# Attention phase: engine for the softmax normalisation, and which quads of the fourth V projection use the seven-product form

A Trainium2 kernel in Tile, reviewed for correctness before it was run.

## The reference

~~~python
import math
import jax, jax.numpy as jnp
from jax import lax
import numpy as np
D_MODEL = 2048
BATCH = 1
SEQ = 256
DEPTH = 2
POOL_WINDOWS = (2, 4, 8, 16)
N_POOL_GROUPS = len(POOL_WINDOWS)
POOL_GROUP_DIM = D_MODEL // N_POOL_GROUPS
HEAD_DIM = 128
N_HEADS = D_MODEL // HEAD_DIM
DILATED_BRANCHES = ((128, 1), (512, 4), (2048, 16))
ATTN_BLOCK = 128
D_FF = 128 * ((8 * D_MODEL // 3 + 127) // 128)
CONV_WIDTH = 3
N_A_LAYERS = DEPTH // 2
N_B_LAYERS = DEPTH - N_A_LAYERS
DEEPNORM_ALPHA = (2.0 * DEPTH) ** 0.25
DEEPNORM_BETA = (8.0 * DEPTH) ** -0.25
LN_EPS = 1e-5
NEG_INF = -1e30
kernel_name = "yoco_pool_dilated_attn_convffn_deepnorm"
def layer_norm(x, g, b):
    xf = x.astype(jnp.float32)
    mu = jnp.mean(xf, axis=-1, keepdims=True)
    var = jnp.mean(jnp.square(xf - mu), axis=-1, keepdims=True)
    y = (xf - mu) * lax.rsqrt(var + LN_EPS) * g.astype(jnp.float32) + b.astype(jnp.float32)
    return y.astype(x.dtype)
def pool_mixer(h, w_in, w_grp, scale, w_out):
    B_, S, D = h.shape
    p = (h @ w_in).reshape(B_, S, N_POOL_GROUPS, POOL_GROUP_DIM).astype(jnp.float32)
    cs = jnp.cumsum(p, axis=1)
    t = jnp.arange(S)
    outs = []
    for g, w in enumerate(POOL_WINDOWS):
        c = cs[:, :, g]
        lag = jnp.pad(c[:, :S - w], ((0, 0), (w, 0), (0, 0)))
        cnt = jnp.minimum(t + 1, w).astype(jnp.float32)[None, :, None]
        outs.append((c - lag) / cnt - p[:, :, g])
    pooled = jnp.stack(outs, axis=2).astype(h.dtype)
    mixed = jnp.einsum('bsgc,gcd->bsgd', pooled, w_grp).reshape(B_, S, D) * scale
    return mixed @ w_out
def _dilated_branch(q, k, v, window, dilation):
    B_, S, H, Dh = q.shape
    L = S // dilation
    wr = window // dilation
    assert wr <= ATTN_BLOCK
    N = B_ * dilation
    def to_res(a):
        return a.reshape(B_, L, dilation, H, Dh).transpose(0, 2, 3, 1, 4).reshape(N, H, L, Dh)
    nb = -(-L // ATTN_BLOCK)
    Lp = nb * ATTN_BLOCK
    qr = jnp.pad(to_res(q), ((0, 0), (0, 0), (0, Lp - L), (0, 0)))
    kr = jnp.pad(to_res(k), ((0, 0), (0, 0), (ATTN_BLOCK, Lp - L), (0, 0)))
    vr = jnp.pad(to_res(v), ((0, 0), (0, 0), (ATTN_BLOCK, Lp - L), (0, 0)))
    qb = qr.reshape(N, H, nb, ATTN_BLOCK, Dh)
    kb = kr.reshape(N, H, nb + 1, ATTN_BLOCK, Dh)
    vb = vr.reshape(N, H, nb + 1, ATTN_BLOCK, Dh)
    kw = jnp.concatenate([kb[:, :, :-1], kb[:, :, 1:]], axis=3)
    vw = jnp.concatenate([vb[:, :, :-1], vb[:, :, 1:]], axis=3)
    s = jnp.einsum('nhbqd,nhbkd->nhbqk', qb, kw).astype(jnp.float32) * (1.0 / math.sqrt(Dh))
    qi = jnp.arange(ATTN_BLOCK)[:, None]
    kj = jnp.arange(2 * ATTN_BLOCK)[None, :]
    dist = ATTN_BLOCK + qi - kj
    band = (dist >= 0) & (dist <= wr)
    key_pos = jnp.arange(nb)[:, None, None] * ATTN_BLOCK - ATTN_BLOCK + kj[None]
    mask = band[None] & (key_pos >= 0)
    s = jnp.where(mask, s, NEG_INF)
    m = jnp.max(s, axis=-1, keepdims=True)
    pr = jnp.exp(s - m)
    den = jnp.sum(pr, axis=-1)
    o = jnp.einsum('nhbqk,nhbkd->nhbqd', pr, vw.astype(jnp.float32)) / den[..., None]
    lse = m[..., 0] + jnp.log(den)
    o = o.reshape(N, H, Lp, Dh)[:, :, :L].reshape(B_, dilation, H, L, Dh)
    o = o.transpose(0, 3, 1, 2, 4).reshape(B_, S, H, Dh)
    lse = lse.reshape(N, H, Lp)[:, :, :L].reshape(B_, dilation, H, L)
    lse = lse.transpose(0, 3, 1, 2).reshape(B_, S, H)
    return o, lse
def dilated_attention(h, k, v, w_q, w_o):
    B_, S, _ = h.shape
    q = (h @ w_q).reshape(B_, S, N_HEADS, HEAD_DIM)
    outs, lses = [], []
    for window, dil in DILATED_BRANCHES:
        o, lse = _dilated_branch(q, k, v, window, dil)
        outs.append(o)
        lses.append(lse)
    wts = jax.nn.softmax(jnp.stack(lses, axis=0), axis=0)
    o = jnp.sum(wts[..., None] * jnp.stack(outs, axis=0), axis=0)
    return o.reshape(B_, S, D_MODEL).astype(h.dtype) @ w_o
def conv_ffn(h, w_up, conv_w, conv_b, w_down):
    S = h.shape[1]
    u = h @ w_up
    up = jnp.pad(u, ((0, 0), (CONV_WIDTH - 1, 0), (0, 0)))
    c = conv_b + up[:, 0:S] * conv_w[0]
    for j in range(1, CONV_WIDTH):
        c = c + up[:, j:j + S] * conv_w[j]
    gate, val = jnp.split(c, 2, axis=-1)
    return (jax.nn.silu(gate) * val) @ w_down
def setup_inputs(seed: int = 0) -> dict:
    key = jax.random.key(seed)
    ks = jax.random.split(key, 20)
    f32 = jnp.float32
    D, G, C, F = D_MODEL, N_POOL_GROUPS, POOL_GROUP_DIM, D_FF
    def nrm(k, shape, scale):
        return jax.random.normal(k, shape, f32) * scale
    return {
        "x": nrm(ks[0], (BATCH, SEQ, D), 1.0),
        "pool_w_in": nrm(ks[1], (N_A_LAYERS, D, D), D ** -0.5),
        "pool_w_grp": nrm(ks[2], (N_A_LAYERS, G, C, C), C ** -0.5),
        "pool_scale": 1.0 + nrm(ks[3], (N_A_LAYERS, D), 0.1),
        "pool_w_out": nrm(ks[4], (N_A_LAYERS, D, D), D ** -0.5 * DEEPNORM_BETA),
        "attn_w_q": nrm(ks[5], (N_B_LAYERS, D, D), D ** -0.5),
        "attn_w_o": nrm(ks[6], (N_B_LAYERS, D, D), D ** -0.5 * DEEPNORM_BETA),
        "shared_w_k": nrm(ks[7], (D, D), D ** -0.5),
        "shared_w_v": nrm(ks[8], (D, D), D ** -0.5 * DEEPNORM_BETA),
        "ffn_w_up": nrm(ks[9], (DEPTH, D, 2 * F), D ** -0.5 * DEEPNORM_BETA),
        "ffn_conv_w": nrm(ks[10], (DEPTH, CONV_WIDTH, 2 * F), CONV_WIDTH ** -0.5),
        "ffn_conv_b": nrm(ks[11], (DEPTH, 2 * F), 0.02),
        "ffn_w_down": nrm(ks[12], (DEPTH, F, D), F ** -0.5 * DEEPNORM_BETA),
        "ln1_g": 1.0 + nrm(ks[13], (DEPTH, D), 0.02),
        "ln1_b": nrm(ks[14], (DEPTH, D), 0.02),
        "ln2_g": 1.0 + nrm(ks[15], (DEPTH, D), 0.02),
        "ln2_b": nrm(ks[16], (DEPTH, D), 0.02),
    }
def reference(x, pool_w_in, pool_w_grp, pool_scale, pool_w_out, attn_w_q, attn_w_o,
              shared_w_k, shared_w_v, ffn_w_up, ffn_conv_w, ffn_conv_b, ffn_w_down,
              ln1_g, ln1_b, ln2_g, ln2_b):
    B_, S, _ = x.shape
    h = x
    k_shared = None
    v_shared = None
    for i in range(DEPTH):
        if i < N_A_LAYERS:
            mix = pool_mixer(h, pool_w_in[i], pool_w_grp[i], pool_scale[i], pool_w_out[i])
        else:
            if i == N_A_LAYERS:
                k_shared = (h @ shared_w_k).reshape(B_, S, N_HEADS, HEAD_DIM)
                v_shared = (h @ shared_w_v).reshape(B_, S, N_HEADS, HEAD_DIM)
            j = i - N_A_LAYERS
            mix = dilated_attention(h, k_shared, v_shared, attn_w_q[j], attn_w_o[j])
        h = layer_norm(DEEPNORM_ALPHA * h + mix, ln1_g[i], ln1_b[i])
        ff = conv_ffn(h, ffn_w_up[i], ffn_conv_w[i], ffn_conv_b[i], ffn_w_down[i])
        h = layer_norm(DEEPNORM_ALPHA * h + ff, ln2_g[i], ln2_b[i])
    return h
_drawn_inputs = setup_inputs
def setup_inputs(seed=0):
    import zlib
    import numpy as np
    out = dict(_drawn_inputs(seed))
    spreads = {}
    factors = {'ffn_conv_b': 8.0}
    for name, (base, spread) in spreads.items():
        noise = np.random.default_rng([zlib.crc32(name.encode()), seed]).standard_normal(out[name].shape)
        drawn = base * np.exp(spread * noise) if base else spread * noise
        out[name] = __import__('jax').numpy.asarray(drawn.astype(out[name].dtype))
    for name, factor in factors.items():
        out[name] = (out[name] * factor).astype(out[name].dtype)
    return out
~~~

## The kernel before

This version passed the check below.

Parts that the change does not touch are left out, as marked.

~~~python
import math
from contextlib import ExitStack
import concourse.bass as bass
import concourse.tile as tile
from concourse import mybir
from concourse._compat import with_exitstack
from concourse.masks import make_identity
F32 = mybir.dt.float32
F32R = mybir.dt.float32r
I32 = mybir.dt.int32
AF = mybir.ActivationFunctionType
OP = mybir.AluOpType
AX = mybir.AxisListType
D = 2048
T = 256
P = 128
NQ = 4
FF = 5504
NF = FF // P
ALPHA = 4.0 ** 0.25
EPS = 1e-5
SP_AHEAD = 3
WARM = 5
WARM2 = 2
LD_AHEAD = 5
NEG = -1e30
@with_exitstack
def trunk(ctx: ExitStack, tc: tile.TileContext, x, pool_w_in, pool_w_grp, pool_scale, pool_w_out,
# ... lines 29 to 31 left out
    V, A, PE = nc.vector, nc.scalar, nc.tensor
    ctx.enter_context(tc.manual_schedule())
    const = ctx.enter_context(tc.tile_pool(name="const", bufs=1))
    rawp = ctx.enter_context(tc.tile_pool(name="rawp", bufs=3))
    wp = ctx.enter_context(tc.tile_pool(name="wp", bufs=SP_AHEAD + 1))
    xcp = ctx.enter_context(tc.tile_pool(name="xcp", bufs=7))
    hp = ctx.enter_context(tc.tile_pool(name="hp", bufs=5))
    lnp = ctx.enter_context(tc.tile_pool(name="lnp", bufs=1))
    psp = ctx.enter_context(tc.tile_pool(name="psp", bufs=4, space=bass.MemoryType.PSUM))
    def pair(nm):
        return psp.tile([P, 2, 512], F32, name=nm, tag="ps")
# ... lines 43 to 64 left out
    def do_load(i, part=None):
# ... lines 66 to 69 left out
        if i not in raw:
            raw[i] = rawp.tile([P, nk, n], F32, name=f"raw{i}", tag="raw")
# ... lines 72 to 82 left out
    def opened_halves(i, r):
        shape = [P, r.shape[1], r.shape[2]]
        wh[i] = wp.tile(shape, F32R, name=f"wh{i}", tag="wh")
        wl[i] = wp.tile(shape, F32R, name=f"wl{i}", tag="wl")
# ... lines 87 to 90 left out
    def split_sums(i, kind):
        h = wh[i] = wp.tile([P, 4, 512], F32R, name=f"wh{i}", tag="wh")
        l = wl[i] = wp.tile([P, 4, 512], F32R, name=f"wl{i}", tag="wl")
# ... lines 94 to 139 left out
    XW = T + 2
# ... lines 141 to 164 left out
    def group(w, r0s, c0, ncol, xqs, post, mode="ab", mids=()):
        ps = []
        for j, (r0, nr) in enumerate(r0s):
            last = j == len(r0s) - 1
            units.append((w[r0:r0 + nr, c0:c0 + ncol],
                          mm_quad(xqs[j], ps, j == 0, last, mode, mids[j] if j < len(mids) else None),
                          (lambda: post(ps)) if last else None))
    def group_tm(w, r0s, c0, ncol, xqs, post, apart=False, seven=(), early=None):
        ps, held = [], []
        def leave():
            early(*ps[2:4])
        def opened():
            t = pair("t")
            ps.append(t[:, 0, :])
            if not apart:
                ps.append(t[:, 1, :])
            if seven:
                t = pair("s")
                ps.extend([t[:, 0, :], t[:, 1, :]])
        opening, closing = (min(seven), max(seven)) if seven else (None, None)
        def mk_seven(kind, j):
            fst, fin, op, cl = j == 0, j == len(r0s) - 1, j == opening, j == closing
            def go(h, l):
                if kind == "a" and fst:
                    opened()
                x, sums = xqs[j](), seven[j]()
                def a(k, t):
                    return lambda hl, kk: x[:, k + 2 * kk, hl, t * P:t * P + P]
# ... lines 193 to 236 left out
        def done():
            if not apart:
                post(0, ps[0])
                if len(seven) < len(r0s):
                    post(1, ps[1])
                else:
# ... lines 243 to 245 left out
        for j, (r0, nr) in enumerate(r0s):
            src = w[r0:r0 + nr, c0:c0 + ncol]
            if j in seven:
                end = None if j < closing else leave if j < len(r0s) - 1 else lambda: (leave(), done())
                units.append((src, mk_seven("a", j), None, "a"))
# ... lines 251 to 253 left out
    def w4(nm):
        return lnp.tile([P, 4, T], F32, name=nm, tag="w4")
    def quad_tile(nm):
        return xcp.tile([P, 4, 2, XW], F32R, name=nm, tag="xc")
# ... lines 258 to 265 left out
    H, XC, XP, ST = {}, {}, {}, {}
    vec, cvec, gbx = [], [], {}
    ident = const.tile([P, P], F32, name="ident")
    ones4 = const.tile([P, P], F32R, name="ones4")
    onesr = const.tile([P, P], F32R, name="onesr")
    epst = const.tile([P, 1], F32, name="epst")
    inv = const.tile([P, 1, 16], F32, name="inv")
    cnt = const.tile([P, 3, P], F32, name="cnt")
    negm = const.tile([P, 3, P], F32, name="negm")
    xsrcs = [lambda j=j: XC[j] for j in range(4)]
    psrcs = [lambda j=j: XP[j] for j in range(4)]
    def resid_last(c, first, lay, which, after):
        def post(ps):
            for m, n, p in pairs(ps):
                y = H[c][:, m:m + n, :]
                if first and c == 0:
                    V.scalar_tensor_tensor(y, y, ALPHA, p[:, :, :T], op0=OP.mult, op1=OP.add)
                else:
                    V.tensor_tensor(y, y, p[:, :, :T], OP.add)
# ... lines 285 to 301 left out
    def square(q, m):
        if m == 0:
            ST["sq"] = lnp.tile([P, 4, T], F32, name="sq", tag="sq")
        A.activation(ST["sq"][:, m:m + 2], H[q][:, m:m + 2], AF.Square)
    def fold(src, acc, nm, dt=F32):
        t2, t1 = ST["w4"][:, 0:2, :], ST["w4"][:, 2, :]
        V.tensor_tensor(t2, src[:, 0:2, :], src[:, 2:4, :], OP.add)
        if acc is None:
            t1 = lnp.tile([P, T], dt, name=nm, tag=nm[0])
# ... lines 311 to 322 left out
    def shift(s, first, lay, which):
# ... lines 324 to 327 left out
        else:
            cs = pools["ffn"].tile([P, 2, T], F32, name="cs", tag="xs", bufs=1)[:, 0:1, :]
        A.activation(cs[:, 0, :], ps[:, :T], AF.Copy, scale=-1.0)
        cb = cs.to_broadcast([P, 4, T])
        ST["S"] = ST["Q"] = None
# ... lines 333 to 344 left out
        def pre(q):
            V.scalar_tensor_tensor(H[q], H[q], ALPHA, cb, op0=OP.mult, op1=OP.add)
        def less(q):
            nc.gpsimd.dma_start(H[q], cb, accum_op=OP.add)
# ... lines 349 to 353 left out
    def xp(q, lay, which, between=None):
# ... lines 355 to 357 left out
        for m in range(4):
            A.activation(t[:, m, 0, :T], H[q][:, m, :], AF.Copy, scale=g[m])
        A.copy(t[:, :, :, T:], gbx[lay, which][:, 4 * q:4 * q + 4].bitcast(F32))
        for m in range(4):
            V.scalar_tensor_tensor(t[:, m, 1, :T], H[q][:, m, :], g[m], t[:, m, 0, :T].bitcast(F32),
                                   op0=OP.mult, op1=OP.subtract)
            if m == 0 and between is not None:
                between()
    def halve_sums():
        ST["sums"] = z = lnp.tile([P, 2, 2, T], F32R, name="sums", tag="sq")
# ... lines 368 to 371 left out
    def chain(ps, lay, which, after):
# ... lines 373 to 378 left out
        rm = lnp.tile([P, 4, T], F32, name="rm", tag="sq")
# ... lines 380 to 384 left out
        V.reciprocal(rs, var)
        V.tensor_tensor(mr, ps[:, :T], rs, OP.mult)
        mb, rb = rm[:, 1:2, :].to_broadcast([P, 4, T]), rm[:, 0:1, :].to_broadcast([P, 4, T])
        g0 = 32 * which
        def norm(q):
            V.tensor_tensor(H[q], H[q], rb, OP.mult)
            V.tensor_tensor(H[q], H[q], mb, OP.subtract)
        def affine(q):
            XC[q] = quad_tile("xc")
            for m in range(4):
                j = 4 * q + m
                A.activation(H[q][:, m, :], H[q][:, m, :], AF.Identity,
                             scale=vec[lay][:, g0 + j:g0 + j + 1], bias=vec[lay][:, g0 + 16 + j:g0 + 17 + j])
            A.copy(XC[q][:, :, 0, :T], H[q])
        def lo(q):
# ... lines 400 to 410 left out
    def norm_evac(ps, nb, dst):
        wgb = lnp.tile([P, 4, 2], F32, name="wgb", tag="wgb", bufs=2)
        for m, n, p in pairs(ps, nb):
            A.copy(wgb[:, m:m + n, :], p[:, :n, T:XW])
        for m0, n, p in pairs(ps, nb):
            V.tensor_tensor(dst(slice(m0, m0 + n)), p[:, :n, :T], ST["rs"].to_broadcast([P, n, T]), OP.mult)
            for m in range(m0, m0 + n):
                t = dst(m)
                V.scalar_tensor_tensor(t, ST["mr"], wgb[:, m, 0:1], t, op0=OP.mult, op1=OP.subtract)
                A.activation(t, t, AF.Identity, scale=-1.0, bias=wgb[:, m, 1:2])
    def turns(mark, n, nb):
        a, b = units[mark:mark + n], units[mark + n:mark + n + nb]
# ... lines 423 to 427 left out
    PADW = 16
    pooled_q, mixed_q = {}, {}
    def pool_post(g):
        def post(ps):
# ... lines 432 to 440 left out
            while sh < w:
                nxt = pp.tile([P, 4, PADW + T], F32, name="sw", tag="sw", bufs=2)
                V.tensor_tensor(nxt[:, :, lo + sh:], cur[:, :, lo + sh:], cur[:, :, lo:PADW + T - sh], OP.add)
                cur, lo, sh = nxt, lo + sh, 2 * sh
            po = pp.tile([P, 4, PADW + T], F32, name="po", tag="sw", bufs=2)[:, :, :T]
            n = w - 1
            e = pp.tile([P, 4, 16], F32, name="edge", tag="edge", bufs=2)
            V.tensor_tensor(e[:, :, :n], cur[:, :, PADW:PADW + n], inv[:, :, :n].to_broadcast([P, 4, n]), OP.mult)
            V.tensor_tensor(po[:, :, :n], e[:, :, :n], p[:, :, PADW:PADW + n], OP.subtract)
            V.scalar_tensor_tensor(po[:, :, n:], cur[:, :, PADW + n:], 1.0 / w, p[:, :, PADW + n:],
                                   op0=OP.mult, op1=OP.subtract)
            def two():
                pooled_q[g] = quad_tile("pooled")
# ... lines 454 to 456 left out
    def grp_post(g):
        def post(ps):
            mixed_q[g] = t = quad_tile("mixed")
            for m in range(4):
                sc = vec[0][:, 64 + 4 * g + m:65 + 4 * g + m]
                A.activation(t[:, m, 0, :T], ps[m][:, :T], AF.Copy, scale=sc)
                V.scalar_tensor_tensor(t[:, m, 1, :T], ps[m][:, :T], sc, t[:, m, 0, :T].bitcast(F32),
                                       op0=OP.mult, op1=OP.subtract)
        return post
    XIN = {}
    def x_quad(q, halves=(0, 1)):
        xin = XIN
        if halves[0] == 0:
            H[q] = hp.tile([P, 4, T], F32, name="h", tag="h")
# ... lines 471 to 554 left out
    def ffn(lay):
# ... lines 556 to 566 left out
        def pads():
            u = pools["ffn"].tile([P, 4, 2 + T], F32, name="u", tag="t4")
# ... lines 569 to 580 left out
        def conv(u, blk0, nb, then, quick=False):
            cv = cvec[lay]
            c = pools["ffn"].tile([P, 4, T], F32, name="c", tag="t4")
            for m in range(nb):
                j = blk0 + m
                A.activation(c[:, m, :], u[:, m, 2:], AF.Identity, scale=cv[:, 2, j:j + 1], bias=cv[:, 3, j:j + 1])
            def tap(i, to):
                for m in range(nb):
                    j = blk0 + m
                    A.activation(to[:, m, :], u[:, m, i:i + T], AF.Copy, scale=cv[:, i, j:j + 1])
                V.tensor_tensor(c[:, :nb], c[:, :nb], to[:, :nb], OP.add)
            def second():
                tap(1, pools["ffn"].tile([P, 4, T], F32, name="a", tag="t4"))
# ... lines 594 to 610 left out
        def left_sums(q, s):
# ... lines 612 to 614 left out
            two = pool.tile([P, 2, 2, 2, P], F32R, name="xs01", tag=tag, bufs=1 if where == "C" else None)
            def apart():
                return [lnp.tile([P, 2, P], F32R, name=f"xs3{nm}", tag=nm) for nm in ("S", "Q")]
            if where == "B":
                one = apart()
            else:
                one = fp.tile([P, 2, 2, P], F32R, name="xs2", tag="xs" if where == "A" else "xsd", bufs=1)
# ... lines 622 to 628 left out
            f = pools["ffn"].tile([P, 4, 2 + T], F32, name="f", tag="t4")[:, :, :T]
# ... lines 630 to 647 left out
        def val_chain(q, nb, mode, ps):
            u = evac(ps, nb, mode)
            def valued(c):
                s = gates.pop(q)
                V.tensor_tensor(s[:, :nb], s[:, :nb], c[:, :nb], OP.mult)
                def three():
                    gq[q] = quad_tile("g")
# ... lines 655 to 692 left out
        def down(n, last):
# ... lines 694 to 698 left out
            for c in range(4):
                sv = {j: (lambda q=q: xs[q]) for j, q in enumerate(qs) if c in sevens.get(q, ())}
                group_tm(w_dn, rows, 512 * c, 512, srcs, tm_post(lay, n, c), apart=last and c == 3,
                         seven=sv, early=early_post(c, not last))
                groups.append(units[mark:])
                del units[mark:]
# ... lines 705 to 731 left out
    HT = {}
    def to_tokens(q):
        if q == 0:
            ST["hb"] = hp.tile([P, 4, T], F32, name="hb", tag="h")
# ... lines 736 to 738 left out
        def to():
            HT[q] = hp.tile([P, 4, T], F32, name="ht", tag="h").rearrange("p a t -> p (a t)").rearrange(
# ... lines 741 to 754 left out
    def to_features(c):
        hb = hp.tile([P, 4, T], F32, name="hb", tag="h")
        hf = hb.rearrange("p m t -> p (m t)")
        V.transpose(hf.rearrange("p (m t c) -> p t m c", m=4, t=2), HT[c].rearrange("p t (m c) -> p t m c", m=4))
        def to():
            H[c] = hp.tile([P, 4, T], F32, name="h", tag="h")
# ... lines 761 to 781 left out
    def tm_post(lay, n, c):
        parts = [slice(0, 256), slice(256, 512)]
        first, last = n == 0, n == 3
        def post(t, ps, half=None):
# ... lines 786 to 788 left out
            if half is None and first:
                V.scalar_tensor_tensor(y, y, ALPHA, ps, op0=OP.mult, op1=OP.add)
            elif half is None:
                V.tensor_tensor(y, y, ps, OP.add)
            elif first:
                V.scalar_tensor_tensor(y[:, parts[half]], y[:, parts[half]], ALPHA, ps[:, :256], op0=OP.mult, op1=OP.add)
                A.activation(y[:, parts[1 - half]], y[:, parts[1 - half]], AF.Copy, scale=ALPHA)
            else:
                V.tensor_tensor(y[:, parts[half]], y[:, parts[half]], ps[:, :256], OP.add)
            if not last:
                return
            if c == 0 and t == 0:
                ST["bn"] = lnp.tile([P, 2, 5, 6], F32, name="bn", tag="bn")
# ... lines 802 to 805 left out
            if c == 2 and t == 1:
                for nm, w in (("g", ln2_g), ("b", ln2_b)):
                    r = rawp.tile([P, 4, 512], F32, name=nm, tag="raw")
# ... lines 809 to 819 left out
        def early():
            for t in range(2):
                for cc in range(3):
                    z = HT[cc][:, t, :]
                    V.tensor_tensor(z, z, ST["g"][:, cc, :], OP.mult)
        def finish0():
            mv = lnp.tile([P, 6], F32, name="mv", tag="mv", bufs=2)
# ... lines 827 to 829 left out
            g, b = [ST["g"][:, cc, :] for cc in range(4)], [ST["b"][:, cc, :] for cc in range(4)]
            V.scalar_tensor_tensor(z[3], z[3], mv[:, 0:1], g[3], op0=OP.subtract, op1=OP.mult)
            V.reciprocal(mv[:, 3:4], mv[:, 2:3])
            V.scalar_tensor_tensor(mv[:, 4:5], mv[:, 0:1], -1.0, mv[:, 3:4], op0=OP.mult, op1=OP.mult)
            w = lnp.tile([P, 2, 512], F32, name="w", tag="sq")
            for cc in range(2):
                A.activation(z[cc], z[cc], AF.Copy, scale=mv[:, 3:4])
                V.scalar_tensor_tensor(w[:, cc, :], g[cc], mv[:, 4:5], b[cc], op0=OP.mult, op1=OP.add)
                nc.gpsimd.dma_start(z[cc], w[:, cc, :], accum_op=OP.add)
            V.scalar_tensor_tensor(z[3], z[3], mv[:, 3:4], b[3], op0=OP.mult, op1=OP.add)
            store(nc.sync, 3, 0)
            def rest():
                t = w4("w2")[:, 0:2, :].rearrange("p a n -> p (a n)")
                V.scalar_tensor_tensor(t, g[2], mv[:, 4:5], b[2], op0=OP.mult, op1=OP.add)
                V.scalar_tensor_tensor(z[2], z[2], mv[:, 3:4], t, op0=OP.mult, op1=OP.add)
                for cc in (2, 0, 1):
                    store(nc.sync, cc, 0)
            return rest
        def finish1():
            mv = lnp.tile([P, 6], F32, name="mv", tag="mv", bufs=2)
# ... lines 850 to 852 left out
            ps = [pair("gb") for cc in range(3)]
            halves = [(cc, ps[cc][:, i, :256], c) for cc in (2, 0, 1) for i, c in enumerate(parts)]
            for cc, to, c in halves:
                PE.matmul(to, ident, b[cc][:, c], start=True, stop=False)
            A.activation(mv[:, 2:3], mv[:, 1:2], AF.Sqrt, bias=epst)
            def centred(c):
                V.scalar_tensor_tensor(z[3][:, c], z[3][:, c], mv[:, 0:1], g[3][:, c], op0=OP.subtract, op1=OP.mult)
            centred(parts[0])
            V.reciprocal(mv[:, 3:4], mv[:, 2:3])
            V.scalar_tensor_tensor(mv[:, 4:5], mv[:, 0:1], -1.0, mv[:, 3:4], op0=OP.mult, op1=OP.mult)
            dg = w4("dg")[:, 0, :P]
            A.activation(dg, ident, AF.Copy, scale=mv[:, 4:5])
            for cc, to, c in halves:
                PE.matmul(to, dg, g[cc][:, c], start=False, stop=True)
            centred(parts[1])
            V.scalar_tensor_tensor(z[3], z[3], mv[:, 3:4], b[3], op0=OP.mult, op1=OP.add)
            store(nc.scalar, 3, 1)
            for i, (cc, to, c) in enumerate(halves):
                V.scalar_tensor_tensor(z[cc][:, c], z[cc][:, c], mv[:, 3:4], to, op0=OP.mult, op1=OP.add)
                store((nc.sync, nc.scalar)[i % 2], cc, 1, c)
        return post
    ffn(0)
    marks.append(len(units))
    scale = 1.0 / math.sqrt(P)
    qk, pr, oq, pT, vts = {}, {}, {}, {}, {}
    def v_tile(c):
        if c not in vts:
            vts[c] = pools["attn"].tile([P, 2, 512], F32, name="vt", tag="vt")
        return vts[c][:, 0, :], vts[c][:, 1, :]
    def v_post(c):
        def post(t, ps, half=0):
            v = v_tile(c)[t][:, 256 * half:]
            V.tensor_tensor(v, v, ps, OP.add)
        return post
    def v_early(c):
        def early(p16, p75):
            v_tile(c)
            w = vts[c].rearrange("p t (b n) -> p (t b) n", b=2)
            right, left, u = (w[:, i, :] for i in (0, 1, 3))
            A.copy(left, p16[:, :256])
            V.tensor_tensor(right, left, p16[:, 256:], OP.add)
            V.tensor_tensor(u, right, p75[:, :256], OP.add)
            V.tensor_tensor(w[:, 0::2, :], w[:, 0::3, :], p75[:, 256:].unsqueeze(1).to_broadcast([P, 2, 256]), OP.add)
        return early
    vsums = {}
    aside = ctx.enter_context(tc.tile_pool(name="aside", bufs=1, space=bass.MemoryType.DRAM))
    parked = {c: aside.tile([P, 4, T], F32, name=f"parked{c}") for c in (0, 3)}
    def park():
        for c in parked:
            nc.gpsimd.dma_start(parked[c], H[c])
    def back(c):
        H[c] = hp.tile([P, 4, T], F32, name="h", tag="h")
        nc.scalar.dma_start(H[c], parked[c])
    def v_sums(q, then):
        ap = pools["attn"]
        x = H[q]
        a11, a12, a21, a22 = (x[:, k::2, t * P:t * P + P] for k, t in ((0, 0), (1, 0), (0, 1), (1, 1)))
        f = hp.tile([P, 4, T], F32, name="f", tag="h") if q in (0, 3) else ap.tile([P, 4, T], F32, name="f", tag="k")
        d = [f[:, i].rearrange("p (k t) -> p k t", k=2) for i in range(4)]
        V.tensor_tensor(d[0], a21, a22, OP.add)
        V.tensor_tensor(d[1], d[0], a11, OP.subtract)
        V.tensor_tensor(d[2], a21, a11, OP.subtract)
        V.tensor_tensor(d[3], a12, d[1], OP.subtract)
        def rest():
            if q == 0:
                u = [hp.tile([P, 4, T], F32R, name=f"xsum{hl}", tag="h") for hl in range(2)]
                vsums[q] = [[z[:, i].rearrange("p (k t) -> p k t", k=2) for z in u] for i in range(4)]
                A.copy(u[0], f)
                V.tensor_tensor(u[1], f, u[0].bitcast(F32), OP.subtract)
                then()
                return
            if q < 3:
                t = quad_tile("xsum")
                vsums[q] = [[t[:, i, hl, :T].rearrange("p (k t) -> p k t", k=2) for hl in range(2)] for i in range(4)]
                split_act(t, f)
                then()
                return
            w = w4("vs0").bitcast(F32R)
            z = ap.tile([P, 2, T], F32R, name="vs3", tag="vs3")
            vs = [[w[:, 0], w[:, 1]], [z[:, 0], z[:, 1]]]
            vs.append([lnp.tile([P, T], F32R, name=f"vs{nm}", tag=nm) for nm in ("S", "Q")])
            vs.append([w[:, 2], w[:, 3]])
            for i, v in enumerate(vs):
                A.copy(v[0], f[:, i])
            for i, v in enumerate(vs):
                V.tensor_tensor(v[1], f[:, i], v[0].bitcast(F32), OP.subtract)
            vsums[q] = [[u.rearrange("p (k t) -> p k t", k=2) for u in v] for v in vs]
            then()
        later(1, rest)
    def qk_post(nm, hq):
        def post(ps):
            later(2 if hq == 0 and nm == "k" else 0, lambda: evac(ps))
        def evac(ps):
            ap = pools["attn"]
            o = ap.tile([P, 4, T], F32, name=nm, tag=nm)
            qk[nm] = o
            if hq == 0 and nm == "k":
                norm_evac(ps, 4, lambda m: o[:, m, :])
            else:
                for m, n, p in pairs(ps):
                    y = o[:, m:m + n, :]
                    if hq == 1 and nm == "k":
                        A.copy(y, p[:, :, :T])
                        continue
                    A.copy(y, p[:, :, T:])
                    V.tensor_tensor(y, y, p[:, :, :T], OP.add)
            if nm == "q":
                s0, b0, b1, o0, o1 = ((2, 4, 7, 8, 11), (2, 4, 7, 12, 14), (10, 12, 15, 16, 19), (3, 4, 5, 8, 9))[hq]
                later(s0, lambda: scores(hq, range(0, 2)))
                later(b0, lambda: blocks(hq, (0, 1)))
                later(s0 + 1, lambda: scores(hq, range(2, 4)))
                if hq == 3:
                    later(s0 + 1, lambda: blocks(hq, (2, 3)))
                else:
                    later(b1, lambda: blocks(hq, (2, 3)))
                later(o0, lambda: outputs(hq, (0, 1)))
                later(o1, lambda: outputs(hq, (2, 3)))
                if hq == 0:
                    v_sums(3, lambda: None)
                    later(6, lambda: v_sums(1, lambda: v_sums(2, lambda: None)))
                    later(11, park)
                    later(17, lambda: v_sums(0, lambda: None))
        return post
    def scores(hq, ms):
        ap = pools["attn"]
        both = pair("s")
        two = ap.tile([P, 2, 3, P], F32, name="p", tag="p", bufs=2)
        mx = ap.tile([P, 6, 2], F32, name="mx", tag="mx", bufs=2)
        parts = ((0, slice(0, P)), (1, slice(P, 3 * P)))
        for m in ms:
            ps, q, k = both[:, m % 2, :], qk["q"][:, m, :], qk["k"][:, m, :]
            PE.matmul(ps[:, 0:P], q[:, :P], k[:, :P], start=True, stop=True)
            PE.matmul(ps[:, P:3 * P], q[:, P:], k, start=True, stop=True)
        sf = two.rearrange("p h a b -> p h (a b)")
        nf, cf = (t.rearrange("p a b -> p (a b)") for t in (negm, cnt))
        V.scalar_tensor_tensor(sf, both[:, :, :3 * P], scale, nf.unsqueeze(1).to_broadcast([P, 2, 3 * P]),
                               op0=OP.mult, op1=OP.add)
        for t, sl in parts:
            V.tensor_reduce(mx[:, t, :], sf[:, :, sl], AX.X, OP.max)
        V.tensor_scalar(mx[:, 2:4], mx[:, 0:2], -1.0, None, op0=OP.mult)
        for h in range(2):
            for t, sl in parts:
                A.activation(sf[:, h, sl], sf[:, h, sl], AF.Exp, bias=mx[:, 2 + t, h:h + 1])
        for h in range(2):
            for t, sl in parts:
                V.scalar_tensor_tensor(sf[:, h, sl], sf[:, h, sl], 1.0, cf[:, sl], op0=OP.mult, op1=OP.mult,
                                       accum_out=mx[:, 4 + t, h:h + 1])
        V.reciprocal(mx[:, 0:2], mx[:, 4:6])
        for h in range(2):
            for t, sl in parts:
                V.tensor_scalar(sf[:, h, sl], sf[:, h, sl], mx[:, t, h:h + 1], None, op0=OP.mult)
        pr[hq, ms[0]] = two
    def blocks(hq, ms):
        two = pr.pop((hq, ms[0]))
        b = hp.tile([P, 6 * P], F32, name="pb", tag="h")
        V.transpose(b, two.rearrange("p h s k -> p (h s k)"))
        pool, tag = (pools["attn"], "pT") if ms[0] == 0 else (lnp, "sq")
        t = pool.tile([P, 2, 3 * P], F32, name="pTs", tag=tag)
        for m in ms:
            pT[hq, m] = t[:, m % 2]
        to = t.rearrange("p h s -> p (h s)").rearrange("p (k a j) -> p a k j", k=6, a=4)
        fr = b.rearrange("p (k b j) -> p b k j", k=6, b=4)
        end = hq == 3 and ms[0] == 2
        def move(by, rows):
            for i in rows:
                for j in range(4):
                    by.dma_start(to[32 * j:32 * j + 32, i], fr[32 * i:32 * i + 32, j])
        other, rows = (nc.scalar, (1,)) if end else (nc.sync, (0, 1))
        later(0 if hq == 3 else 1, lambda: move(nc.gpsimd, [i for i in range(4) if i not in rows]))
        later(1, lambda: move(other, rows))
    def outputs(hq, ms):
        if ms[0] == 0:
            oq[hq] = quad_tile("o")
        vt = vts[hq]
        last = hq == 3 and ms[0] == 2
        both = None if last else pair("o")
        for m in ms:
            hd = slice(m * P, (m + 1) * P)
            ps = bank("o") if last else both[:, m % 2, :]
            t = pT.pop((hq, m))
            PE.matmul(ps[:, :T], vt[:, 0, hd], t[:, :T], start=True, stop=False)
            PE.matmul(ps[:, P:T], vt[:, 1, hd], t[:, T:], start=False, stop=True)
            if last:
                hi = oq[hq][:, m, 0, :T]
                A.copy(hi, ps[:, :T])
                V.tensor_tensor(oq[hq][:, m, 1, :T], ps[:, :T], hi.bitcast(F32), OP.subtract)
        if not last:
            o = oq[hq][:, ms[0]:ms[0] + 2]
            A.copy(o[:, :, 0, :T], both[:, :, :T])
            V.tensor_tensor(o[:, :, 1, :T], both[:, :, :T], o[:, :, 0, :T].bitcast(F32), OP.subtract)
    def v_group(hq):
        js = (1, 0, 3, 2) if hq == 3 else (0, 1, 2, 3)
        seven = {0: (3,), 1: (1, 2, 3), 2: js, 3: (0, 3)}[hq]
        group_tm(shared_w_v, [rows4[j] for j in js], 512 * hq, 512, [xsrcs[j] for j in js], v_post(hq),
                 seven={i: (lambda j=j: vsums[j]) for i, j in enumerate(js) if j in seven}, early=v_early(hq))
    for hq in range(4):
        x0 = hq == 0
        group(shared_w_k, rows4, 512 * hq, 512, psrcs if x0 else xsrcs, qk_post("k", hq),
              mode="x" if x0 else "a" if hq == 1 else "ab")
        if hq == 1:
            v_group(hq)
        group(attn_w_q[0], rows4, 512 * hq, 512, xsrcs, qk_post("q", hq))
        if hq != 1:
            v_group(hq)
    for c, at in ((0, 2), (3, 4)):
        before.setdefault(len(units) + at, []).append(lambda c=c: back(c))
    add_last(attn_w_o[0], rows4, [lambda j=j: oq[j] for j in range(4)], True, 1, 0, after=to_tokens)
    marks.append(len(units))
    ffn(1)
    marks.append(len(units))
    with tc.tile_pool(name="start", bufs=1) as stp:
        one1 = stp.tile([P, P], F32, name="one1")
        for q in range(NQ):
            for t in range(2):
                XIN[q, t] = stp.tile([P, 512], F32, name=f"xin{q}{t}")
            halves = [slice(0, 256), slice(256, 512)] if q == 0 else [slice(0, 512)]
            for i, h in enumerate(halves):
                for t in range(2):
                    nc.sync.dma_start(XIN[q, t][:, h], x[0, t * P:(t + 1) * P, 512 * q:512 * q + 512][:, h])
                if q == 0:
                    for k in (2 * i, 2 * i + 1):
                        do_load(0, k)
                        do_load(1, k)
            if q == 1:
                do_load(2)
            if q == 0:
                make_identity(nc, ident)
                V.memset(one1, 1.0)
                warm = bank("warm")
                for i in range(WARM):
                    PE.matmul(warm[:, :P], one1, one1, start=True, stop=True)
        state["loaded"], state["split"] = 3, 3
        A.activation(ones4, one1, AF.Copy, scale=4.0 / D)
        A.activation(onesr, one1, AF.Copy, scale=1.0 / D)
        V.memset(epst, EPS)
        for c in range(16):
            nc.gpsimd.memset(inv[:, :, c:c + 1], 1.0 / (c + 1))
        x_quad(0, (0,))
        warm = bank("warm")
        for i in range(WARM2):
            PE.matmul(warm[:, :P], one1, one1, start=True, stop=True)
        run_units(4)
    with tc.tile_pool(name="pool", bufs=1) as pp:
        pools["pool"] = pp
        pools["pb"] = [pp.tile([P, 4, PADW + T], F32, name=f"pb{i}") for i in range(2)]
        for b in pools["pb"]:
            V.memset(b[:, :, :PADW], 0.0)
        vrow, crow = [], []
        for l in range(2):
            n = 80 if l == 0 else 64
            r = pp.tile([80, P], F32, name=f"vrow{l}")
            for j, w in enumerate((ln1_g, ln1_b, ln2_g, ln2_b)):
                nc.gpsimd.dma_start(r[16 * j:16 * j + 16], w[l].rearrange("(k p) -> k p", p=P))
            if l == 0:
                nc.gpsimd.dma_start(r[64:80], pool_scale[0].rearrange("(k p) -> k p", p=P))
            vrow.append((r, n))
            cr = pp.tile([2 * NF, 4, P], F32, name=f"crow{l}")
            nc.gpsimd.dma_start(cr[:, 0:3, :], ffn_conv_w[l].rearrange("j (k p) -> k j p", p=P))
            nc.gpsimd.dma_start(cr[:, 3, :], ffn_conv_b[l].rearrange("(k p) -> k p", p=P))
            crow.append(cr)
        def late_consts(l):
            r, n = vrow[l]
            ps = bank("vT")
            PE.transpose(ps[:, :n], r[:n], ident[:n, :n])
            t = const.tile([P, 80], F32, name=f"vec{l}")
            A.copy(t[:, :n], ps[:, :n])
            vec.append(t)
            for which in ((0, 1) if l == 0 else (0,)):
                gx = const.tile([P, 16, 2, 2], F32R, name=f"gb{l}{which}")
                gb = t[:, 32 * which:32 * which + 32].rearrange("p (s k) -> p k s", s=2)
                A.copy(gx[:, :, 0, :], gb)
                V.tensor_tensor(gx[:, :, 1, :], gb, gx[:, :, 0, :].bitcast(F32), OP.subtract)
                gbx[l, which] = gx
            ps = bank("cT")
            for j in range(4):
                PE.transpose(ps[:, 128 * j:128 * j + 2 * NF], crow[l][:, j, :], ident[:2 * NF, :2 * NF])
            t = const.tile([P, 4, 2 * NF], F32, name=f"cv{l}")
            A.copy(t, ps.rearrange("p (j c) -> p j c", j=4)[:, :, :2 * NF])
            cvec.append(t)
        def masks(i):
            both = lnp.tile([P, 4, T], F32, name="dist", tag="sq")
            dist, fm = (both[:, j, :P] for j in range(2))
            two = w4("idist")
            idist, im = (two[:, j, :P].bitcast(I32) for j in range(2))
            nc.gpsimd.iota(dist, pattern=[[-1, P]], base=P * (i == 1), channel_multiplier=1,
                           allow_small_or_imprecise_dtypes=True)
            cn = cnt[:, i, :]
            V.tensor_copy(idist, dist)
            V.tensor_scalar(cn, dist, float(P), None, op0=OP.is_le)
            for dil in (4, 16):
                V.tensor_scalar(im, idist, dil - 1, None, op0=OP.bitwise_and)
                V.tensor_copy(fm, im)
                V.scalar_tensor_tensor(cn, fm, 0.0, cn, op0=OP.is_equal, op1=OP.add)
            V.scalar_tensor_tensor(cn, dist, 0.0, cn, op0=OP.is_ge, op1=OP.mult)
            V.tensor_scalar(negm[:, i, :], cn, 0.0, NEG, op0=OP.is_equal, op1=OP.mult)
            if i == 0:
                for t in (cnt, negm):
                    A.copy(t[:, 2, :], t[:, 0, :])
        for i in range(2):
            later(9 + i, lambda i=i: masks(i))
        later(2, lambda: late_consts(0))
        later(3, lambda: late_consts(1))
        run_units(marks[0])
    with tc.tile_pool(name="ffn0", bufs=4) as fp:
        pools["ffn"] = fp
        run_units(marks[1])
    with tc.tile_pool(name="attn", bufs=1) as ap:
        pools["attn"] = ap
        run_units(marks[2])
    with tc.tile_pool(name="ffn1", bufs=4) as fp:
        pools["ffn"] = fp
        run_units(marks[3])
_INS = ["x", "pool_w_in", "pool_w_grp", "pool_scale", "pool_w_out", "attn_w_q", "attn_w_o", "shared_w_k",
        "shared_w_v", "ffn_w_up", "ffn_conv_w", "ffn_conv_b", "ffn_w_down", "ln1_g", "ln1_b", "ln2_g", "ln2_b"]
_OUTS = [((1, 256, 2048), "float32")]
def kernel(**inputs):
    import numpy as _np
    import concourse.bacc as _bacc
    import concourse.tile as _tile
    from concourse import mybir as _mybir
    from concourse.bass_utils import run_bass_kernel_spmd as _run
    nc = _bacc.Bacc("TRN2", target_bir_lowering=False, num_devices=1)
    arrays, args = {}, []
    for name in _INS:
        a = _np.ascontiguousarray(inputs[name])
        arrays[f"in_{name}_dram"] = a
        args.append(nc.dram_tensor(f"in_{name}_dram", a.shape, _mybir.dt.from_np(a.dtype), kind="ExternalInput").ap())
    for i, (shape, dtype) in enumerate(_OUTS):
        dt = _mybir.dt.from_np(_np.dtype(dtype))
        args.append(nc.dram_tensor(f"out_{i}_dram", shape, dt, kind="ExternalOutput").ap())
    with _tile.TileContext(nc) as tc:
        trunk(tc, *args)
    r = _run(nc, [arrays], core_ids=[0])
    got = tuple(r.results[0][f"out_{i}_dram"] for i in range(len(_OUTS)))
    return got[0]
~~~

## The change

The change moves the per-row softmax normalisation in `scores` from the vector engine to the scalar engine, as an in-place Copy with a per-partition scale. It also lets the fourth V column group use the seven-product scheme on quad 1 as well as quads 0 and 3. The sums in `vsums[1]` are reused to save matmul work, and the freed vector time pays for the additional weight sums.

~~~diff
--- before.py
+++ after.py
@@ -999,9 +999,9 @@
                                        accum_out=mx[:, 4 + t, h:h + 1])
         V.reciprocal(mx[:, 0:2], mx[:, 4:6])
         for h in range(2):
             for t, sl in parts:
-                V.tensor_scalar(sf[:, h, sl], sf[:, h, sl], mx[:, t, h:h + 1], None, op0=OP.mult)
+                A.activation(sf[:, h, sl], sf[:, h, sl], AF.Copy, scale=mx[:, t, h:h + 1])
         pr[hq, ms[0]] = two
     def blocks(hq, ms):
         two = pr.pop((hq, ms[0]))
         b = hp.tile([P, 6 * P], F32, name="pb", tag="h")
@@ -1041,9 +1041,9 @@
             A.copy(o[:, :, 0, :T], both[:, :, :T])
             V.tensor_tensor(o[:, :, 1, :T], both[:, :, :T], o[:, :, 0, :T].bitcast(F32), OP.subtract)
     def v_group(hq):
         js = (1, 0, 3, 2) if hq == 3 else (0, 1, 2, 3)
-        seven = {0: (3,), 1: (1, 2, 3), 2: js, 3: (0, 3)}[hq]
+        seven = {0: (3,), 1: (1, 2, 3), 2: js, 3: (0, 1, 3)}[hq]
         group_tm(shared_w_v, [rows4[j] for j in js], 512 * hq, 512, [xsrcs[j] for j in js], v_post(hq),
                  seven={i: (lambda j=j: vsums[j]) for i, j in enumerate(js) if j in seven}, early=v_early(hq))
     for hq in range(4):
         x0 = hq == 0
~~~

## The check

The check is the build for the chip, then a run in the instruction-level simulator with its race detector on. The run must end, and the outputs must be finite and agree with the reference within bounds. The ways it can end:

A. it passes
B. a data race: two accesses to the same memory (SBUF, PSUM or DRAM) that nothing orders, a PSUM bank conflict among them
C. a semaphore race: a wait that different increments can meet, or an increment or clear that is not ordered with a wait and can change what the wait sees
D. deadlock or hang: instructions wait on each other for ever, whether the build finds the cycle, the simulator stops, or the run times out
E. NaN or inf turns up in an output or on the way
F. wrong values: finite, but they differ from the reference by more than the check allows
G. a read of memory that was never written or still holds another tile's data, or an access out of bounds
H. the build refuses the kernel: no space, an operand or instruction that the hardware rules do not allow, or a check of the builder such as low-precision accumulation
I. the chip stops the program with an error

## The review, before the run

**Normalisation on ScalarE.** `A.activation(sf[:, h, sl], sf[:, h, sl], AF.Copy, scale=mx[:, t, h:h + 1])` computes the same product. Per-partition scale operands with Copy already occur in `grp_post` and `xp`. The Trainium skill's ScalarE page allows a `[128,1]` scale pointer and says copy sits in every table set, so there is no table problem. The input comes from V, `mx` from `V.reciprocal`, and the reader is `V.transpose` in `blocks`. Tile orders all three through tile accesses. Safe.

**Seven-product indices.** With `js = (1, 0, 3, 2)`, the set `(0, 1, 3)` gives positions 0, 1 and 2. So `opening` moves from 1 to 0, and `closing` stays 2. The group still ends with a plain quad, so `leave` still fires at position 2 and `post(1, ps[1])` still takes the full width. Group 2 already opens on a seven.

One half of `ps[1]` may now be first written by the plain quad without start. The opening start cleared that bank's written bits, so on the chip the write overwrites that half.

**Lifetime of `vsums[1]`.** This place deserves the least trust. For q = 1 and 2 the sums live in `quad_tile("xsum")`, tag `xc`, in `xcp` with `bufs=7`. XC[0..3] stay live through the last V group, leaving three slots for xsum1, xsum2 and `oq[0..3]`. Every `oq` stays live until the `attn_w_o` groups.

Each seven appears to make two units: the "a" append passes None as its post, while `end` is computed for another. Counting from the start of attention:
- K0 0–3, Q0 4–7, V0 8–12
- K1 13–16, V1 17–23, Q1 24–27
- K2 28–31, Q2 32–35, V2 36–43
- K3 44–47, Q3 48–51, V3 from 52

`oq[0]` is made at 7+8 = 15. `oq[1]` is made at 27+12 = 39, exactly the second unit of quad 1 in V2, formerly the last use of xsum1. `oq[2]` is made at 35+16 = 51 and formerly took xsum2's slot, free since 41. The offsets look tuned to these releases.

Now xsum1 is read again at units 52 and 53. At 39 all seven slots are held: four XC, xsum1, xsum2 and `oq[0]`. `oq[1]` must wait for xsum2, read until 41. With strict program order across engines this already has no solution. With per-engine order, the weights for 40 and 41 are split ahead (`SP_AHEAD = 3`) and PSUM is open, so PE can pass.

At 51 the slots hold four XC, xsum1, `oq[0]` and `oq[1]`. The first write of `oq[2]`, `A.copy(o[:, :, 0, :T], both[:, :, :T])`, must wait for xsum1 or XC[1], both read at 52–53. Q3's `evac` is also due at 51, but it is queued later than `outputs(2, …)`, so its `A.copy(y, p[:, :, T:])` sits behind the blocked copy.

PSUM has `bufs=4` pairs. Q3 holds two and `o` holds one, so one is free. V3's `opened()` needs two, `t` and `s`. PE cannot finish 52–53 until ACT drains Q3 or `o`, and ACT waits for PE to release xsum1. That is a cycle.

It is avoided only if Q3's evacuation goes ahead of `outputs(2)`. `tc.manual_schedule()` suggests the written order is kept. The bodies of `later` and `run_units` are not shown, which is the remaining doubt.

**Other buffers.**
- `vsums[0]` occupies two `h` slots and is now released at 55 instead of 54. `blocks(3)` is due at 55, and its weights are already split. Tight but satisfiable.
- The `w4`, `S` and `Q` tiles of `vsums[3]` are held one unit longer, and their next users come after V3.
- `vt` for group 3 is first written at closing, after `outputs(2)` has read the old one.
- `before` uses `len(units)`, so the `back` calls shift with the added unit.
- Semaphores are all Tile's.

Chances: A 0.19, B 0.01, C 0.01, D 0.71, E 0.01, F 0.03, G 0.02, H 0.02, I 0.00.

Forecast: D

## The result

The version deadlocked.

~~~text
DeadlockException: Deadlock detected!
Tile o_11233 (needed by I-11239, InstTensorCopy from kernel.py::1041) is waiting for a slot of tag 'xc' of pool 'xcp' (bufs=7); all of that tag's slots are held by o_10714, o_9720, xc_8984, xc_9047, xc_9110, xc_9159, xsum_9655.
Tile t_11268 (needed by I-11276, InstMatmult from kernel.py::205) is waiting for a slot of tag 'ps' of pool 'psp' (bufs=4); all of that tag's slots are held by acc_11060, acc_11061, o_11234, s_11269.
Tile raw257_11321 (needed by I-11322, InstDMACopy from kernel.py::75) is waiting for a slot of tag 'raw' of pool 'rawp' (bufs=3); all of that tag's slots are held by raw252_11110, raw254_11192, raw256_11288.
If the tiles on a line above must be live at the same time, raise bufs= for their tag or give some of them another tag.
  line 1183, in kernel: with _tile.TileContext(nc) as tc:
~~~

## Why

**The fault.** The line is `seven = {0: (3,), 1: (1, 2, 3), 2: js, 3: (0, 1, 3)}[hq]`. Adding quad 1 to the fourth V group extends the life of `vsums[1]`, which sits in a `quad_tile("xsum")`. That tile shares tag `xc` of `xcp` (`bufs=7`) with the four `XC` tiles and the `oq` tiles.

**Slot count when `oq[2]` is first written.** The last V group that reads `vsums[2]` is group 2. Before the change the same held for `vsums[1]`. Four `XC`, `oq[0]` and `oq[1]` then made six, and `oq[2]` was the seventh. After the change `vsums[1]` is still needed in group 3, so the count is eight in seven slots.

**The message, in code order.**
1. The tool lists two held `o` tiles, `o_9720` and `o_10714`, so the waiting `o_11233` is the third, `oq[2]`. Its first writer is I-11239 at line 1041, `A.copy(o[:, :, 0, :T], both[:, :, :T])`, on ScalarE.
2. The next tile number, `o_11234`, is the PSUM pair that `outputs` creates right after it.
3. `t_11268` and `s_11269` come later and are consecutive, as `opened()` creates them: `t = pair("t")`, then `t = pair("s")`. The V group that follows `outputs(2, (0, 1))` and the Q3 accumulators is V3. So PE has already issued all of V2.
4. With V2 past, nothing reads `vsums[2]` again. The one remaining holder named xsum, `xsum_9655`, must be `vsums[1]`.

The copy at line 1041 needs `xsum_9655` or an `XC` tile released. Their last readers are in V3, later in code order. Quad 1 comes first there, because `js = (1, 0, 3, 2)`. PE ran ahead into V3 and gave the last free PSUM pair to `s_11269`. It then stopped at I-11276, which needs `t_11268`.

All four pairs are held. `o_11234` is drained by the blocked copy and the `V.tensor_tensor` after it. `acc_11060` and `acc_11061` are, by code order, Q3's two pairs, drained by `evac`, which begins with `A.copy(y, p[:, :, T:])` on ScalarE. `s_11269` can only be released by V3 itself. ScalarE waits for PE and PE waits for ScalarE.

The `raw257_11321` line reads as a consequence: weight loads back up once their consumers stop. It names no tile of the cycle.

**What has no part.** The `A.activation(sf[:, h, sl], sf[:, h, sl], AF.Copy, scale=mx[:, t, h:h + 1])` line allocates nothing and, in code order, moves no tile's first or last use. No waiter or holder in the message belongs to `scores`: its pair is also named `s`, but the number of `s_11269`, right after `t_11268`, ties that tile to `opened()`. That the version would build with this line alone was not run.

**Smallest repair (not run).** Restore `3: (0, 3)` and keep the ScalarE normalisation. This ends the life of `vsums[1]` in V2 again, as in the version that passed, so it removes the cause. Raising `xcp` to `bufs=8` is one of the two remedies the tool names, the other being another tag. Such a tile takes 4·2·258·4 = 8256 bytes per partition, and whether SBUF has that room is not shown. Moving Q3's evacuation ahead of `outputs(2, (0, 1))` would open two PSUM pairs, but its effect on the other offsets is not known.

**What is not settled.** The bodies of `later`, `run_units` and `mm_quad` are left out. That Q3's `evac` is queued behind the blocked copy is inferred from the `acc` pairs still being held and from no other waiter being listed.

## On a chip

No program reaches the chip, because the exception is raised at the TileContext while the kernel is built. If that order were emitted with waits for those slots, ScalarE and TensorE would wait on each other for ever. This rests on the cycle in the message and on the Trainium skill's "Debugging Trainium Hangs", which lists an unsatisfiable set of dependencies among the causes of hangs.

## The review in hindsight

The review was right, and the cycle it described fits what the tool reports. The deciding step was "At 51 the slots hold four XC, xsum1, `oq[0]` and `oq[1]`", followed by "one is free. V3's `opened()` needs two, `t` and `s`." The message lists those seven `xc` holders. It also shows `s_11269` holding the last PSUM pair while `t_11268` waits, and the waiting copy at line 1041 is the one the review quoted.

The other step that mattered was not stopping at the eight-in-seven count. A slot released by later code can still be reached if another engine runs ahead, so the review went on to ask whether PE could get there, and found PSUM closing the loop. It marked its one open point, whether Q3's evacuation comes before `outputs(2)`. The `acc` pairs still held at the deadlock are consistent with its guess.

## What to carry to other kernels

When a change gives a tile one more reader, find the new last reader and recount every tile of that tag alive at each first write of the tag up to that reader, not only at the line changed. If the count exceeds `bufs`, ask whether the engine that frees a slot can run ahead to that point, and count the other pools it needs on the way, PSUM pairs first. In the passing version the slots that `vsums[1]` and `vsums[2]` gave up were the ones left for `oq[1]` and `oq[2]`, so neither sum could still be live at the first write of `oq[2]` within seven slots.
